# A change to a kernel

A Trainium2 kernel in raw Bass. Each change is traced through the code before it is run; then its result is given, and at the end why.

## The inputs

From the reference program:

~~~python
D_MODEL = 1024
BATCH = 1
SEQ = 512
DEPTH = 2
GRID_W = 64
CTX_LEN = 256
MIX_WIDTH = D_MODEL
F_GROUPS = 4
F_CH = MIX_WIDTH // 2 // F_GROUPS
F_WIDTH = F_GROUPS * F_CH
H_DIFF = 4
DH = MIX_WIDTH // 2 // H_DIFF // 2
DV = 2 * DH
QK_WIDTH = H_DIFF * 2 * DH
ATT_WIDTH = H_DIFF * DV
F0 = 0
Q0 = F0 + F_WIDTH
K0 = Q0 + QK_WIDTH
V0 = K0 + QK_WIDTH
G0 = V0 + ATT_WIDTH
EVEN_IN = G0 + MIX_WIDTH
CONV_WIDTH = MIX_WIDTH
CONV_K = 3
ODD_IN = 4 * CONV_WIDTH
N_EVEN = (DEPTH + 1) // 2
N_ODD = DEPTH // 2
ROPE_BASE = 10000.0
Q_BLOCK = 128
EPS = 1e-6
ATTN_SCALE = DH ** -0.5
HEAD_DIM = 64
A_HEADS = 8
A_KV = 2
B_HEADS = 8
B_KV = 2
C_HEADS = 16
D_FF = 2816
WINDOW = 128
NA_KH = 8
NA_KW = 16
ROPE_THETA = 10000.0
EVEN_IN_2 = (A_HEADS + 2 * A_KV + B_HEADS + 2 * B_KV) * HEAD_DIM
EVEN_OUT = (A_HEADS + B_HEADS) * HEAD_DIM
ODD_IN_2 = 3 * C_HEADS * HEAD_DIM
ODD_OUT = C_HEADS * HEAD_DIM
NEG_INF = -1e30
_drawn_inputs = setup_inputs
def setup_inputs(seed=0):
    out = dict(first_inputs(seed))
    for name, value in second_inputs(seed + 1).items():
        if name != "x":
            out[name + "_2"] = value
    return out
def setup_inputs(seed=0):
    import zlib
    import numpy as np
    out = dict(_drawn_inputs(seed))
    spreads = {}
    factors = {'even_q_norm': 8.0,
     'even_k_norm': 8.0,
     'even_lambda_q1': 8.0,
     'even_subln': 6.927,
     'mix_norm_2': 2.692,
     'a_q_norm_2': 8.0,
     'a_k_norm_2': 8.0,
     'b_sink_2': 64.0,
     'c_rel_bias_2': 7.107}
    for name, (base, spread) in spreads.items():
        noise = np.random.default_rng([zlib.crc32(name.encode()), seed]).standard_normal(out[name].shape)
        drawn = base * np.exp(spread * noise) if base else spread * noise
        out[name] = __import__('jax').numpy.asarray(drawn.astype(out[name].dtype))
    for name, factor in factors.items():
        out[name] = (out[name] * factor).astype(out[name].dtype)
    return out
~~~

## The kernel

This version passes the check below. Parts that the changes do not touch are left out, as marked.

~~~python
import math
from contextlib import ExitStack
import concourse.bass as bass
from concourse import mybir
import numpy as np
P = 128
F32 = mybir.dt.float32
F32R = mybir.dt.float32r
ALU = mybir.AluOpType
ACT = mybir.ActivationFunctionType
AX = mybir.AxisListType
D = 1024
TOK = 512
CTX = 256
KEYS = TOK + CTX
DH = 64
# ... lines 17 to 19 left out
NA_KW = 16
# ... lines 21 to 42 left out
VEC = {}
# ... lines 44 to 47 left out
    VEC[_name] = _c
    _c += _n
NVEC = _c
SCALE = DH ** -0.5
CALLS = []
# ... lines 53 to 65 left out
def chunks_of(j):
    return [k for k in (j - 1, j, j + 1) if 0 <= k < 4]
BAND = [(j, k) for j in range(4) for k in chunks_of(j)]
def build(nc, wstream, vecs, lams, xt, ctxt, cmat, rope, dft, wmask, nmask, nbias, out):
    with ExitStack() as ctx:
# ... lines 71 to 77 left out
        ar = sb("ar", [P, 30720], F32R)
        x = sb("x", [P, KT, TOK])
        vec = sb("vec", [P, NVEC])
        mat = sb("mat", [P, 5, P])
        rt = sb("rt", [P, 4, TOK])
        tb = sb("tb", [P, 8, TOK])
        nb = sb("nb", [P, 5, TOK])
        par = sb("par", [P, 120])
        tiny = sb("tiny", [P, 64])
        still = sb("still", [P, 4])
        c_win = sb("c_win", [P, KT, 15])
        pb = ctx.enter_context(nc.psum_tensor("pb", [P, 8, 512], F32))
        ident, ones, bones, rot_axial, rot_1d = (mat[:, i, :] for i in range(5))
        sq = [nb[:, 0, :], nb[:, 1, :]]
        acc, sd, rstd = nb[:, 2, :], nb[:, 3, :], nb[:, 4, :]
        def area(off, a, b):
            return ar[:, off:off + a * b].rearrange("p (a b) -> p a b", a=a)
        def vcol(name, i=0):
            return vec[:, VEC[name] + i:VEC[name] + i + 1]
        HA = [area(0, KT, KEYS), area(KT * KEYS, KT, KEYS)]
        DFTN = [[area(14336 + 4096 * m + 2048 * s, 4, TOK) for s in range(2)] for m in range(2)]
        FAB = [[area(22528 + 2048 * b + 1024 * s, 4, 256) for s in range(2)] for b in range(2)]
        FU = [[area(26624 + 1024 * b + 512 * s, 1, TOK)[:, 0, :] for s in range(2)] for b in range(2)]
        DFTC = [area(28672 + 256 * s, 1, 256)[:, 0, :] for s in range(2)]
        KA = [area(14336 + 3072 * s, 4, KEYS) for s in range(2)]
        QA = [area(20480 + 2048 * s, 4, TOK) for s in range(2)]
        VA = [area(24576 + 3072 * s, 6, TOK) for s in range(2)]
        PTA = [area(3072 * s, 6, TOK) for s in range(2)]
        YA = [area(6144 + 4096 * s, KT, TOK) for s in range(2)]
        H = [area(4096 * s, KT, TOK) for s in range(2)]
        A_FFN = [area(8192 + JT * TOK * s, JT, TOK) for s in range(2)]
# ... lines 109 to 115 stand in the diff
        O_QK = [[[area(17408 + 2048 * b + 1024 * w + 512 * s, 1, TOK)[:, 0, :] for s in range(2)]
                 for w in range(2)] for b in range(2)]
        O_PT = [[ar[:, 21504 + 13 * P * (2 * b + s):21504 + 13 * P * (2 * b + s + 1)] for s in range(2)]
                for b in range(2)]
        O_P = [tb[:, :, :].rearrange("p a b -> p (a b)")[:, 3 * P * i:3 * P * (i + 1)] for i in range(6)]
        def pt_tiles(u, part):
            h, j = divmod(u, 4)
            k0, n = chunks_of(j)[0], len(chunks_of(j))
            first = j if j < 2 else j - 2
# ... lines 125 to 134 stand in the diff
        s_hi = sem("w_hi_split")
        s_still = sem("still_zero")
        s_split = sem("w_split")
        s_group = sem("groups_multiplied")
        s_ada = sem("ada_groups_multiplied")
        s_ev = sem("banks_evacuated")
        s_ld = {n: sem("loaded_" + n) for n in ("vec", "mat", "x", "ctx", "rope", "dft", "dftc", "x2", "wmask", "lams",
                                                 "nmask")}
# ... lines 143 to 154 left out
        s_vhi, s_vlo, s_vt = sem("v_hi"), sem("v_lo"), sem("v_turned")
# ... lines 156 to 159 left out
        s_zero = sem("band_corners_zeroed")
        s_lam = sem("lambda_exp")
        at = {n: sem("attn_" + n) for n in ("s", "mx", "e", "p", "t", "hi", "lo", "o", "ob", "osq", "oss", "oln", "ors",
                                            "y", "yhi", "ylo")}
        bt = {n: sem("attn2_" + n) for n in ("s", "mx", "e", "es", "r", "p", "t", "hi", "lo", "o", "yhi", "ylo")}
        ct = {n: sem("attn3_" + n) for n in ("s", "mx", "e", "p", "t", "hi", "lo", "o", "yhi", "ylo", "qk_hi", "bm")}
        ht = {n: sem("conv_" + n) for n in ("s", "yhi", "ylo")}
        ft = {n: sem("ffn_" + n) for n in ("s", "a", "ahi", "alo")}
        NORMS = ["n0", "n0c", "n1", "n2", "n3", "n4", "n5", "n6", "n7", "n8"]
        ns = {n: sem(f"norm_{n}") for n in ("sq", "acc", "ss", "ln", "rs", "t", "hi", "lo")}
# ... lines 170 to 177 left out
        FFN_X = {"ffn0": "n2", "ffn1": "n4", "ffn2": "n5", "ffn3": "n7"}
        FFN_NEXT = {"ffn0": "n3", "ffn1": "n5", "ffn2": "n6", "ffn3": "n8"}
        FFN_NUM = {"ffn0": 0, "ffn1": 1, "ffn2": 2, "ffn3": 3}
# ... lines 181 to 197 left out
        def _(sp):
            def free(seg, back, t=0):
# ... lines 200 to 202 left out
                else:
                    sp.wait_ge(s_split, t * RAW + (SPL0[seg] + back + 1))
# ... lines 205 to 219 left out
        def _(pool):
            pool.memset(still[:, :], 0.0).then_inc(s_still, 1)
            pool.wait_ge(s_still, 1)
            def split(g, n, t=0, guard=True):
                j = n % RAW
                pool.wait_ge(s_raw[j], t * 16 + 16 * (g // RAW + 1))
                if guard:
                    pool.wait_ge(s_group, t * RAW + (n - SPLIT + 1))
                pool.tensor_tensor(still[:, 0:1], still[:, 1:2], still[:, 2:3], ALU.add)
                pool.tensor_scalar(w_hi[:, n % SPLIT, :], raw[:, j, :], 1.0, 1.0, ALU.mult, ALU.mult)\
                    .then_inc(s_hi, 1)
                pool.wait_ge(s_hi, t * RAW + (n + 1))
                pool.tensor_tensor(w_lo[:, n % SPLIT, :], raw[:, j, :], w_hi[:, n % SPLIT, :].bitcast(F32),
                                   ALU.subtract).then_inc(s_split, 1)
            masks = rt[:, 0:3, :].rearrange("p a b -> p (a b)")
            biases = rt[:, 2:4, :].rearrange("p a b -> p (a b)")
            def bias_mask(u):
                h, j = divmod(u, 4)
                cs = chunks_of(j)
                n, first, at_mask = P * len(cs), (cs[0] - j + 1) * P, BAND.index((j, cs[0])) * P
                if j == 0:
                    pool.wait_ge(s_nb[h % 2], 16 * (h // 2 + 1))
                if u >= 6:
                    pool.wait_ge(ct["t"], u - 5)
                b0 = 256 + 384 * (h % 2) + first
                pool.tensor_tensor(O_P[u % 6][:, 0:n], biases[:, b0:b0 + n], masks[:, at_mask:at_mask + n],
                                   ALU.add).then_inc(ct["bm"], 1)
            for seg, groups in SEGMENTS:
# ... lines 248 to 268 stand in the diff
                if seg == "odd2_qk":
                    pool.wait_ge(s_ld["nmask"], 16)
                    pool.wait_ge(ns["lo"], norm0("n6", "lo") + KT)
                    for b in range(2):
                        for part in range(2):
                            pool.tensor_scalar(O_PT[b][part][:, 6 * P:7 * P], ident, 0.0, 0.0, ALU.mult, ALU.mult)\
                                .then_inc(s_zero, 1)
                    for i in range(3):
                        split(g0 + i, n0 + i)
# ... lines 278 to 290 left out
        def _(pe):
# ... lines 292 to 395 left out
            def qk_extra(c):
# ... lines 397 to 401 left out
                if roped:
                    seg, m = CALLS[c][:2]
# ... lines 404 to 449 left out
            def scores_a(u, m):
# ... lines 451 to 454 left out
                rows = slice(64 * m, 64 * m + 64)
# ... lines 456 to 506 left out
            two_groups(TILE0["even_out"], SPL0["even_out"], lambda b, k: YA[b][:, k, :],
                       lambda k: pe.wait_ge(at["ylo"], k + 1))
# ... lines 509 to 520 left out
            for m in range(8):
                bank_free(TILE0["odd_out"] + m)
                group(m % 4, SPL0["odd_out"] + m, lambda b, k: YO[b][:, k, :],
                      (lambda k: pe.wait_ge(ht["ylo"], k + 1)) if m == 0 else None)
            def ffn(name):
                n0, t0, norm, i = SPL0[name], TILE0[name], FFN_X[name], FFN_NUM[name]
# ... lines 527 to 544 left out
            for m in range(12):
                tile_no = TILE0["even2"] + m
# ... lines 547 to 549 left out
                        qk_extra(12 + m - 1)
                    if m >= 9:
                        qk_extra(18 + m - 9)
                group(m % 4, SPL0["even2"] + m, lambda b, k: H[b][:, k, :], h_ready("n3") if m == 0 else None,
                      middle=extras)
                if m in (7, 8):
                    pe.wait_ge(s_ev, tile_no)
                    for t in range(4):
# ... lines 558 to 621 stand in the diff
                pe.wait_ge(s_ev, TILE0["odd2_v"])
                for i in range(4):
                    n = SPL0["odd2_v"] + 4 * half + i
                    arrived(n)
                    for kk in range(2):
                        k = 2 * i + kk
                        if half == 0:
                            pe.wait_ge(ns["lo"], norm0("n6", "lo") + k + 1)
                        for t in range(4):
                            for q, (a, b) in enumerate(PASSES):
                                mm = pe.matmul(pb[:, 4 * half + t, :], H[a][:, k, t * P:(t + 1) * P],
# ... lines 633 to 635 left out
            def scores_c(u):
                h, j = divmod(u, 4)
                if u >= 3:
                    pe.wait_ge(ct["mx"], u - 2)
                pe.wait_ge(s_ev, TILE0["odd2_qk"] + 2 * (h // 2) + 2)
                rows = slice(64 * (h % 2), 64 * (h % 2) + 64)
                lo, hi = chunks_of(j)[0], chunks_of(j)[-1] + 1
                qq, kk = O_QK[(h // 2) % 2]
                for i, (a, b) in enumerate(PASSES):
                    mm = pe.matmul(pb[:, C_BANKS[u % 3], 0:(hi - lo) * P], qq[a][rows, j * P:(j + 1) * P],
                                   kk[b][rows, lo * P:hi * P], start=(i == 0), stop=(i == 2))
                mm.then_inc(ct["s"], 1)
            def turn_c(u):
                pe.wait_ge(ct["p"], u + 1)
                if u >= 2:
                    pe.wait_ge(ct["lo"], u - 1)
                for c in range(len(chunks_of(u % 4))):
# ... lines 653 to 658 stand in the diff
                    pe.wait_ge(ct["lo"], 4 * h + 4)
                    if h >= 1:
# ... lines 661 to 667 stand in the diff
                                   start=(c == 0 and i == 0), stop=(c == 3 and i == 2))
                if c == 3:
                    mm.then_inc(ct["o"], 1)
            def qk_piece(n):
                m, piece = divmod(n, 4)
                if piece == 0:
                    pe.wait_ge(s_ev, TILE0["odd2_qk"] + (m - 1 if m > 1 else -4))
                    arrived(SPL0["odd2_qk"] + m)
                for k in (2 * piece, 2 * piece + 1):
                    for i, (a, b) in enumerate(PASSES):
# ... lines 678 to 693 left out
            for m in range(8):
                bank_free(TILE0["odd2_out"] + m)
                group(m % 4, SPL0["odd2_out"] + m, lambda b, k: O_VY[b][:, k, :],
                      (lambda k: pe.wait_ge(ct["ylo"], 2 * k + 2)) if m == 0 else None)
            ffn("ffn3")
        @block.scalar
        def _(act):
            act.dma_start(vec[:, :], vecs).then_inc(s_ld["vec"], 16)
# ... lines 702 to 708 left out
            def norm_rstd(norm, bank=7, n=TOK, dst=rstd):
# ... lines 710 to 715 left out
                act.activation(dst[:, 0:n], sd[:, 0:n], ACT.Exp, scale=-0.5).then_inc(ns["rs"], 1)
            def norm_hi(norm, k, dst, t_in, shift=None):
                act.wait_ge(ns["t"], norm0(norm, "t") + k + 1)
                if shift is None:
                    act.activation(dst, t_in, ACT.Copy).then_inc(ns["hi"], 1)
# ... lines 721 to 812 left out
            for u in range(19):
# ... lines 814 to 816 left out
                if u < 16:
                    for m in range(2):
# ... lines 819 to 821 left out
                        act.activation(pbuf(u)[:, m * KEYS:(m + 1) * KEYS],
                                       pb[:, 4 + 2 * m:6 + 2 * m, :].rearrange("p a b -> p (a b)")[:, 0:KEYS],
                                       ACT.Exp, bias=tiny[:, 16 + 2 * (u % 2) + m:17 + 2 * (u % 2) + m],
                                       accum_out=tiny[:, 20 + 2 * (u % 2) + m:21 + 2 * (u % 2) + m])\
# ... lines 826 to 849 left out
            def next_norm(norm, m, evacuated):
                act.wait_ge(s_ev, evacuated)
                if norm in LATER:
# ... lines 853 to 855 left out
                    act.activation(tile(H[0], m), xtile(m), ACT.Copy, scale=scale).then_inc(ns["hi"], 1)
# ... lines 857 to 861 left out
            def hi_tiles(norm, shift=None, permute=False):
                for k in range(KT):
                    act.wait_ge(ns["t"], norm0(norm, "t") + k + 1)
                    dst, src = H[0][:, k, :], tb[:, k % 2, :]
                    if permute:
                        dst, src = col_order(dst), by_column(src)
                    if shift is None:
                        act.activation(dst, src, ACT.Copy).then_inc(ns["hi"], 1)
                    else:
                        act.activation(dst, src, ACT.Identity, bias=par[:, shift + k:shift + k + 1])\
                            .then_inc(ns["hi"], 1)
            tail("n1", TILE0["even_out"])
            hi_tiles("n1", 56)
            with act.Fori(0, 8) as t:
# ... lines 876 to 878 left out
                act.activation(tile(YO[0], t), tb[:, 6, :], ACT.Copy).then_inc(ht["yhi"], 1)
# ... lines 880 to 894 left out
            dest = {0: E_Q[0][0][:, 0, :], 1: E_Q[0][0][:, 1, :], 2: E_Q[0][0][:, 2, :], 3: E_Q[0][0][:, 3, :],
                    4: E_K[0][0], 5: E_K[1][0], 8: E_Q[1][0][:, 0, :], 9: E_Q[1][0][:, 1, :],
                    10: E_Q[1][0][:, 2, :], 11: E_Q[1][0][:, 3, :]}
            c = 12
            for m in range(12):
                if m not in (6, 7):
                    act.wait_ge(s_group, SPL0["even2"] + m + 1)
                    if CALLS[c][2] is not None:
                        qk_square(c, m % 4)
                    qk_rest(c, dest[m])
# ... lines 905 to 946 stand in the diff
            ffn("ffn1")
            ffn("ffn2")
            hi_tiles("n6", permute=True)
            for half in range(2):
                for t in range(4):
                    act.wait_ge(s_group, SPL0["odd2_v"] + 4 * half + 4)
                    act.activation(O_VY[0][:, 4 * half + 1:4 * half + 5, t * P:(t + 1) * P],
                                   pb[:, 4 * half + t, :].rearrange("p (a b) -> p a b", a=4), ACT.Copy)\
                        .then_inc(s_vhi, 1)
# ... lines 956 to 970 left out
            for u in range(64 + 7):
                if u % 4 == 3 and (u + 5) // 4 < 16:
                    qk_hi((u + 5) // 4)
                if 3 <= u < 67:
# ... lines 975 to 978 left out
                    if v in (0, 4):
                        act.wait_ge(s_zero, 4 + 2 * (v // 4) + 2)
                    cs = len(chunks_of(v % 4))
                    act.activation(pt_tiles(v, 0), pb[:, CT_BANKS[v % 2], 0:cs * P]
                                   .rearrange("p (a b) -> p a b", a=cs), ACT.Copy).then_inc(ct["hi"], 1)
                if u < 64:
                    h, j = divmod(u, 4)
                    p = O_P[u % 6][:, 0:P * len(chunks_of(j))]
                    act.wait_ge(ct["mx"], u + 1)
                    act.activation(p, p, ACT.Exp, bias=tiny[:, 8 + u % 4:9 + u % 4],
                                   accum_out=tiny[:, 12 + u % 4:13 + u % 4]).then_inc(ct["e"], 1)
                    if j == 3 and h + 2 < 16:
                        load_bias(h + 2)
                if u >= 7 and (u - 7) % 4 == 3:
                    h = (u - 7) // 4
                    rows = slice(64 * (h % 2), 64 * (h % 2) + 64)
                    act.wait_ge(ct["o"], h + 1)
                    act.activation(O_VY[0][rows, h // 2, :], pb[rows, 7, :], ACT.Copy).then_inc(ct["yhi"], 1)
# ... lines 997 to 1003 left out
        def _(dve):
            chain = [0]
            def link(ins):
                chain[0] += 1
                ins.then_inc(s_dve, 1)
                dve.wait_ge(s_dve, chain[0])
# ... lines 1010 to 1031 left out
            for which in range(2):
# ... lines 1033 to 1036 left out
                ins = dve.scalar_tensor_tensor(par[:, 16 + 8 * which:24 + 8 * which],
# ... lines 1038 to 1049 left out
                    dve.tensor_tensor(dst_lo, t_buf, dst_hi, ALU.subtract).then_inc(ns["lo"], 1)
# ... lines 1051 to 1078 left out
            for m in range(6):
# ... lines 1080 to 1085 left out
                if 1 <= m < 5:
                    g = m - 1
                    for half in range(2):
                        dve.wait_ge(s_fab_hi, 2 * g + half + 1)
                        dst = [FAB[g % 2][s][:, 2 * half:2 * half + 2, :].rearrange("p a b -> p (a b)")
# ... lines 1091 to 1157 left out
            for u in range(19):
# ... lines 1159 to 1164 left out
                if 1 <= u <= 16:
                    v = u - 1
                    for half in range(2):
                        cols = slice((v % 4) * P, (v % 4) * P + P)
# ... lines 1169 to 1221 left out
            def norm_tiles(norm, scale, shift=None, permute=False):
                dve.wait_ge(ns["rs"], norm0(norm, "rs") + 1)
                for k in range(KT + 1):
                    if k < KT:
                        norm_now(norm, k, x[:, k, :], rstd, scale(k), tb[:, k % 2, :])
                    if k >= 1:
                        q = k - 1
                        lo, hi, t_in = H[1][:, q, :], H[0][:, q, :].bitcast(F32), tb[:, q % 2, :]
                        if permute:
                            lo, hi, t_in = col_order(lo), col_order(hi), by_column(t_in)
# ... lines 1232 to 1239 left out
            with dve.Fori(0, 8) as t:
# ... lines 1241 to 1245 left out
                n0, t0 = SPL0["odd_in"], TILE0["odd_in"]
                dve.wait_ge(s_group, t * 4 + (n0 + 1))
                dve.tensor_copy(tb[:, 0, :], pb[:, 0, :]).then_inc(s_ev, 1)
                dve.wait_ge(s_group, t * 4 + (n0 + 2))
                dve.wait_ge(s_ev, t * 4 + (t0 + 1))
                dve.tensor_tensor(padded[:, 1:TOK + 1], tb[:, 0, :], pb[:, 1, :], ALU.mult).then_inc(s_ev, 1)
# ... lines 1252 to 1257 left out
                dve.wait_ge(s_group, t * 4 + (n0 + 3))
                dve.tensor_tensor(tb[:, 2, :], tb[:, 1, :], pb[:, 2, :], ALU.mult).then_inc(s_ev, 1)
                dve.wait_ge(ht["s"], t + 1)
                dve.wait_ge(s_ev, t * 4 + (t0 + 3))
                dve.tensor_tensor(tb[:, 6, :], tb[:, 2, :], tb[:, 3, :], ALU.mult).then_inc(s_ev, 1)
                dve.wait_ge(ht["yhi"], t + 1)
                dve.tensor_tensor(tile(YO[1], t), tb[:, 6, :], tile(YO[0], t).bitcast(F32), ALU.subtract)\
                    .then_inc(ht["ylo"], 1)
            chain[0] += 8 * LINKS
            tail("n2", "odd_out", 1, SPL0["odd_out"], TILE0["odd_out"], lambda m: par[:, 72 + m:73 + m])
            def ffn(name):
                n0, t0, i = SPL0[name], TILE0[name], FFN_NUM[name]
                dve.wait_ge(ns["rs"], norm0(FFN_X[name], "rs") + 1)
                with dve.Fori(0, JT // 2) as t:
                    for j in range(2):
                        dve.wait_ge(s_group, t * 4 + (n0 + 2 * j + 1))
                        dve.tensor_tensor(tb[:, j, :], pb[:, 2 * j, :], rstd, ALU.mult).then_inc(s_ev, 1)
                        dve.wait_ge(s_group, t * 4 + (n0 + 2 * j + 2))
                        dve.tensor_tensor(tb[:, 4 + j, :], pb[:, 2 * j + 1, :], rstd, ALU.mult).then_inc(s_ev, 1)
# ... lines 1277 to 1287 left out
            dest = {m: [E_Q[0][s][:, m, :] for s in range(2)] for m in range(4)}
            dest.update({4: E_K[0], 5: E_K[1]})
            dest.update({8 + m: [E_Q[1][s][:, m, :] for s in range(2)] for m in range(4)})
            c = 12
            for m in range(12):
                dve.wait_ge(s_group, SPL0["even2"] + m + 1)
                if m in (6, 7):
                    dve.tensor_copy(tb[:, m, :], pb[:, m % 4, :]).then_inc(s_ev, 1)
                else:
                    qk_gain(c, m % 4)
# ... lines 1298 to 1360 stand in the diff
            def qk_lo(m):
                i, w = divmod(m, 2)
                dve.wait_ge(ct["qk_hi"], m + 1)
                dve.scalar_tensor_tensor(O_QK[i % 2][w][1], pb[:, m % 2, :], SCALE if w == 0 else 1.0,
                                         O_QK[i % 2][w][0].bitcast(F32), ALU.mult, ALU.subtract)\
                    .then_inc(s_ev, 1)
            qk_lo(0)
            qk_lo(1)
            for u in range(64 + 7):
                if u % 4 == 3 and (u + 5) // 4 < 16:
                    qk_lo((u + 5) // 4)
                if u < 64:
                    h, j = divmod(u, 4)
                    n = P * len(chunks_of(j))
                    p, mx = O_P[u % 6][:, 0:n], tiny[:, 8 + u % 4:9 + u % 4]
# ... lines 1376 to 1379 left out
                    dve.tensor_scalar(mx, tiny[:, 40 + u % 2:41 + u % 2], -1.0, None, ALU.mult)\
                        .then_inc(ct["mx"], 1)
                if 1 <= u < 65:
# ... lines 1383 to 1387 left out
                    dve.tensor_scalar(p, p, r, None, ALU.mult).then_inc(ct["p"], 1)
                if 3 <= u < 67:
                    v = u - 3
                    cs = len(chunks_of(v % 4))
                    dve.wait_ge(ct["hi"], v + 1)
                    dve.tensor_tensor(pt_tiles(v, 1), pb[:, CT_BANKS[v % 2], 0:cs * P]
                                      .rearrange("p (a b) -> p a b", a=cs), pt_tiles(v, 0).bitcast(F32),
                                      ALU.subtract).then_inc(ct["lo"], 1)
                if u >= 7 and (u - 7) % 4 == 3:
                    h = (u - 7) // 4
                    rows = slice(64 * (h % 2), 64 * (h % 2) + 64)
                    dve.wait_ge(ct["yhi"], h + 1)
                    dve.tensor_tensor(O_VY[1][rows, h // 2, :], pb[rows, 7, :], O_VY[0][rows, h // 2, :].bitcast(F32),
                                      ALU.subtract).then_inc(ct["ylo"], 1)
# ... lines 1402 to 1407 left out
def constants():
    f = np.float32
    ident, ones = np.eye(P, dtype=f), np.ones((P, P), f)
    head = np.kron(np.eye(2, dtype=f), np.ones((DH, DH), f))
# ... lines 1412 to 1421 left out
    half = DH // 2
# ... lines 1423 to 1444 left out
def kernel(**inputs):
# ... lines 1446 to 1487 left out
    def cols(v):
# ... lines 1489 to 1491 left out
    def rows(v):
# ... lines 1493 to 1504 left out
    for cc in range(NA_KW):
        for r in range(ROWS):
            first = 32 + (NA_KW - 1) - NA_KW - cc
# ... lines 1508 to 1522 left out
~~~

## The check

Each version is built for the chip and then run in the instruction-level simulator with its race detector on. The run must end, and the outputs must be finite and agree with the reference within bounds. A version can fail by a data race, a semaphore race, a deadlock, NaN or inf, wrong values, a read of memory that it has not written, or a refusal by the build. The simulator fills memory that was never written with NaN and refuses most reads of bytes that still belong to an earlier tile. The race detector takes semaphore waits and drains, with what follows from them, as order. Queue order serves between TensorE's matmuls and transposes, except in the row-tile case below; on another engine it does not order a compute instruction's write after an earlier compute instruction's read, whatever the distance. It also counts as data races, when nothing orders them, two engines on one PSUM bank and 32-partition quadrant, reads included; two matmuls from different row tiles of one tiling mode into one bank and quadrant; and two Pool instructions in which different Q7 cores both read or both write the same 16 partitions, the cores being counted from each operand's start partition. A wait on an engine's compute instruction covers its earlier compute instructions. Most reads of SBUF or PSUM bytes last written under another tensor's name are refused, padding included.

## Change 1, to the kernel above

~~~diff
--- before.py
+++ after.py
@@ -109,7 +109,8 @@
         YO = [area(8192 + 4096 * s, KT, TOK) for s in range(2)]
         E_Q = [[area(8192 + 6144 * g + 2048 * s, 4, TOK) for s in range(2)] for g in range(2)]
         E_K = [[area(8192 + 6144 * g + 4096 + 512 * s, 1, TOK)[:, 0, :] for s in range(2)] for g in range(2)]
-        E_V = [[area(8192 + 6144 * g + 5120 + 512 * s, 4, P) for s in range(2)] for g in range(2)]
+        E_VP = [[ar[:, o:o + 8 * P].rearrange("p (s k c) -> p s k c", s=2, k=4)
+                 for o in (8192 + 6144 * g + 5120, 20480 + 1024 * g)] for g in range(2)]
         E_PT = [[area(4096 * b + 2048 * s, 4, TOK) for s in range(2)] for b in range(2)]
         Y2 = [area(22528 + 4096 * s, KT, TOK) for s in range(2)]
         O_VY = [area(8192 + 4608 * s, 9, TOK) for s in range(2)]
@@ -125,10 +126,11 @@
             whole = O_PT[h % 2][part][:, first * P:(first + 12) * P].rearrange("p (k c) -> p k c", k=4)
             return whole[:, k0:k0 + n, (j - first) * P:(j - first + 1) * P]
         C_WIN = tb[:, 3, 0:KT * 14].rearrange("p (k c) -> p k c", k=KT)
-        S_BANKS = (4, 5, 0)
+        S_BANKS = ((0, 1), (4, 5))
+        T_BANKS = (3, 6, 7)
         C_BANKS = (4, 5, 3)
         CT_BANKS = (6, 2)
-        P_ROWS = (0, 1, 2, 4)
+        P_ROWS = ((0, 1), (2, 4), (5, 6))
         PASSES = ((0, 0), (0, 1), (1, 0))
         W = (w_hi, w_lo)
         s_raw = [sem(f"raw_loaded{i}") for i in range(RAW)]
@@ -248,21 +250,23 @@
                 if seg.startswith("ada"):
                     continue
                 g0, n0 = RAW0[seg], SPL0[seg]
+                if seg == "even2":
+                    for i in range(groups):
+                        split(g0 + i, n0 + i)
+                        if 2 <= i < 6:
+                            half = E_VP[(i - 2) // 2][i % 2]
+                            pool.memset(half.rearrange("p s k c -> p (s k c)").bitcast(F32), 0.0).then_inc(s_zero, 1)
+                    continue
                 if seg == "even2_out":
                     split(g0, n0)
                     split(g0 + 1, n0 + 1)
-                    for u in range(64):
-                        if u in (34, 38):
-                            b = (u - 34) // 4
-                            pool.wait_ge(bt["o"], 7 + b)
-                            for part in range(2):
-                                pool.tensor_scalar(E_PT[b][part][:, 1, 3 * P:4 * P], ident, 0.0, 0.0, ALU.mult,
-                                                   ALU.mult).then_inc(s_zero, 1)
-                        n = TOK if u < 32 else P * len(chunks_of(u % 4))
-                        p = tb[:, P_ROWS[u % 4], 0:n]
-                        pool.wait_ge(bt["r"], u + 1)
-                        pool.tensor_scalar(p, p, tiny[:, 44 + u % 4:45 + u % 4], 1.0, ALU.mult, ALU.mult)\
-                            .then_inc(bt["p"], 1)
+                    for w in range(32):
+                        n = TOK if w < 16 else P * len(chunks_of(w % 4))
+                        pool.wait_ge(bt["r"], w + 1)
+                        for side in range(2):
+                            p = tb[:, P_ROWS[w % 3][side], 0:n]
+                            pool.tensor_scalar(p, p, tiny[:, 40 + 2 * (w % 4) + side:41 + 2 * (w % 4) + side], 1.0,
+                                               ALU.mult, ALU.mult).then_inc(bt["p"], 1)
                     for i in range(2, groups):
                         split(g0 + i, n0 + i)
                     continue
@@ -558,64 +562,67 @@
                         mm = pe.transpose(pb[:, m - 3, t * P:(t + 1) * P], tb[:, m - 1, t * P:(t + 1) * P], ident)
                     mm.then_inc(s_vt, 1)
             qk_extra(21)
-            def unit_b(u):
-                return u // 32, (u % 32) // 8, (u % 8) // 4, u % 4
-            def scores_b(u):
-                g, i, s, j = unit_b(u)
-                if u >= 3:
-                    pe.wait_ge(bt["e"], u - 2)
-                rows = slice(64 * s, 64 * s + 64)
+            def pair_b(w):
+                return w // 16, (w % 16) // 4, w % 4
+            def scores_b(w):
+                g, i, j = pair_b(w)
+                if w >= 2:
+                    pe.wait_ge(bt["e"], 2 * (w - 2) + 2)
                 lo, hi = (0, 4) if g == 0 else (chunks_of(j)[0], chunks_of(j)[-1] + 1)
                 for q, (a, b) in enumerate(PASSES):
-                    mm = pe.matmul(pb[:, S_BANKS[u % 3], 0:(hi - lo) * P], E_Q[g][a][rows, i, j * P:(j + 1) * P],
-                                   E_K[g][b][rows, lo * P:hi * P], start=(q == 0), stop=(q == 2))
-                mm.then_inc(bt["s"], 1)
-            def turn_b(u):
-                g, i, s, j = unit_b(u)
-                pe.wait_ge(bt["p"], u + 1)
-                if u >= 2:
-                    pe.wait_ge(bt["lo"], u - 1)
-                n = 4 if g == 0 else len(chunks_of(j))
-                for c in range(n):
-                    mm = pe.transpose(pb[:, 6 + u % 2, c * P:(c + 1) * P], tb[:, P_ROWS[u % 4], c * P:(c + 1) * P],
-                                      ident)
-                mm.then_inc(bt["t"], 1)
-            GLOBAL = [(k, 0, 4) for k in range(4)]
-            BANDED = [(1, 0, 4), (0, 0, 2), (2, 1, 4), (3, 2, 4)]
-            def values_b(n):
-                head, c = divmod(n, 4)
-                g = head // 8
-                if c == 0:
-                    pe.wait_ge(bt["lo"], 4 * head + 4)
-                    if head >= 2:
-                        pe.wait_ge(bt["ylo"], head - 1)
-                    if g == 1:
-                        pe.wait_ge(s_zero, 2 * (head % 2) + 2)
-                k, q0, q1 = (BANDED if g else GLOBAL)[c]
-                for q, (a, b) in enumerate(PASSES):
-                    mm = pe.matmul(pb[:, 2 + head % 2, q0 * P:q1 * P], E_V[g][a][:, k, :],
-                                   E_PT[head % 2][b][:, k, q0 * P:q1 * P],
-                                   start=(c == 0 and q == 0), stop=(c == 3 and q == 2))
-                if c == 3:
+                    for side in range(2):
+                        rows = slice(64 * side, 64 * side + 64)
+                        mm = pe.matmul(pb[:, S_BANKS[w % 2][side], 0:(hi - lo) * P],
+                                       E_Q[g][a][rows, i, j * P:(j + 1) * P], E_K[g][b][rows, lo * P:hi * P],
+                                       start=(q == 0), stop=(q == 2))
+                        if q == 2:
+                            mm.then_inc(bt["s"], 1)
+            def turn_b(w):
+                g, i, j = pair_b(w)
+                for side in range(2):
+                    n = 2 * w + side
+                    pe.wait_ge(bt["p"], n + 1)
+                    if n >= 3:
+                        pe.wait_ge(bt["lo"], n - 2)
+                    for c in range(4 if g == 0 else len(chunks_of(j))):
+                        mm = pe.transpose(pb[:, T_BANKS[n % 3], c * P:(c + 1) * P],
+                                          tb[:, P_ROWS[w % 3][side], c * P:(c + 1) * P], ident)
+                    mm.then_inc(bt["t"], 1)
+            GLOBAL = [[(k, 2 * half, 2 * half + 2) for k in range(4)] for half in range(2)]
+            BANDED = [[(1, 0, 2), (0, 0, 2), (2, 1, 2)], [(2, 2, 4), (3, 2, 4), (1, 2, 3)]]
+            def values_b(half, side):
+                head = half // 2
+                g = head // 4
+                pe.wait_ge(bt["lo"], 4 * half + 2 + side + 1)
+                if side == 0 and half % 2 == 0 and head >= 1:
+                    pe.wait_ge(bt["ylo"], head)
+                pieces = (BANDED if g else GLOBAL)[half % 2]
+                for c, (k, q0, q1) in enumerate(pieces):
+                    for q, (a, b) in enumerate(PASSES):
+                        mm = pe.matmul(pb[:, 2, q0 * P:q1 * P], E_VP[g][a][:, side, k, :],
+                                       E_PT[side][b][:, k, q0 * P:q1 * P],
+                                       start=(side == 0 and c == 0 and q == 0),
+                                       stop=(side == 1 and c == len(pieces) - 1 and q == 2))
+                if side == 1:
                     mm.then_inc(bt["o"], 1)
             pe.wait_ge(s_ev, TILE0["even2"] + 12)
-            pe.wait_ge(s_vlo, 4)
+            pe.wait_ge(s_vlo, 6)
             pe.wait_ge(s_qlo, 17)
-            for u in range(64 + 8):
-                if u == 3:
+            for w in range(32 + 4):
+                if w == 1:
                     pe.wait_ge(s_qlo, 22)
-                if u < 64:
-                    scores_b(u)
-                if u >= 8:
-                    values_b(u - 8)
-                if 3 <= u < 67:
-                    turn_b(u - 3)
+                if w < 32:
+                    scores_b(w)
+                if 2 <= w < 34:
+                    turn_b(w - 2)
+                if w >= 4:
+                    values_b((w - 4) // 2, w % 2)
             for m in range(8):
                 bank_free(TILE0["even2_out"] + m)
                 if m == 2:
-                    pe.wait_ge(bt["ylo"], 16)
+                    pe.wait_ge(bt["ylo"], 8)
                 group(m % 4, SPL0["even2_out"] + m, lambda b, k: Y2[b][:, k, :],
-                      (lambda k: pe.wait_ge(bt["ylo"], 2 * k + 2)) if m == 0 else None)
+                      (lambda k: pe.wait_ge(bt["ylo"], k + 1)) if m == 0 else None)
             ffn("ffn1")
             ffn("ffn2")
             for half in range(2):
@@ -653,6 +660,7 @@
                     mm = pe.transpose(pb[:, CT_BANKS[u % 2], c * P:(c + 1) * P], O_P[u % 6][:, c * P:(c + 1) * P],
                                       ident)
                 mm.then_inc(ct["t"], 1)
+            WHOLE = [(1, 0, 4), (0, 0, 2), (2, 1, 4), (3, 2, 4)]
             def values_c(n):
                 h, c = divmod(n, 4)
                 if c == 0:
@@ -661,7 +669,7 @@
                         pe.wait_ge(ct["ylo"], h)
                     if h < 2:
                         pe.wait_ge(s_zero, 4 + 2 * h + 2)
-                k, q0, q1 = BANDED[c]
+                k, q0, q1 = WHOLE[c]
                 for i, (a, b) in enumerate(PASSES):
                     mm = pe.matmul(pb[:, 7, q0 * P:q1 * P], O_VY[a][:, h // 2 + 1, k * P:(k + 1) * P],
                                    O_PT[h % 2][b][:, (3 * k + q0) * P:(3 * k + q1) * P],
@@ -905,42 +913,47 @@
                     c += 1
                 if m in (8, 9):
                     act.wait_ge(s_vt, m - 7)
-                    act.activation(E_V[m - 8][0].rearrange("p a b -> p (a b)"), pb[:, m - 4, :], ACT.Copy)\
-                        .then_inc(s_vhi, 1)
+                    act.wait_ge(s_zero, 2 * (m - 7))
+                    for side in range(2):
+                        cols = slice(64 * side, 64 * side + 64)
+                        act.activation(E_VP[m - 8][0][:, side, :, cols],
+                                       pb[:, m - 4, :].rearrange("p (k c) -> p k c", k=4)[:, :, cols], ACT.Copy)\
+                            .then_inc(s_vhi, 1)
             act.wait_ge(s_qlo, 22)
             act.dma_start(tb[:, 3, 0:3 * P], wmask).then_inc(s_ld["wmask"], 16)
-            for u in range(64 + 8):
-                if 3 <= u < 67:
-                    v = u - 3
-                    head, j = v // 4, v % 4
-                    c0, cs = (0, 4) if v < 32 else (chunks_of(j)[0], len(chunks_of(j)))
-                    act.wait_ge(bt["t"], v + 1)
-                    if j == 0 and head >= 2:
-                        act.wait_ge(bt["o"], head - 1)
-                    act.activation(E_PT[head % 2][0][:, c0:c0 + cs, j * P:(j + 1) * P],
-                                   pb[:, 6 + v % 2, 0:cs * P].rearrange("p (a b) -> p a b", a=cs),
-                                   ACT.Copy).then_inc(bt["hi"], 1)
-                if u < 64:
-                    g, j = u // 32, u % 4
+            for w in range(32 + 5):
+                if w >= 8 and w % 4 == 0:
+                    head = (w - 8) // 4
+                    act.wait_ge(bt["o"], 2 * head + 2)
+                    act.activation(Y2[0][:, head, :], pb[:, 2, :], ACT.Copy).then_inc(bt["yhi"], 1)
+                if 2 <= w < 34:
+                    v = w - 2
+                    j = v % 4
+                    c0, cs = (0, 4) if v < 16 else (chunks_of(j)[0], len(chunks_of(j)))
+                    if v % 2 == 0 and v >= 4:
+                        act.wait_ge(bt["o"], v // 2 - 1)
+                    for side in range(2):
+                        n = 2 * v + side
+                        act.wait_ge(bt["t"], n + 1)
+                        act.activation(E_PT[side][0][:, c0:c0 + cs, j * P:(j + 1) * P],
+                                       pb[:, T_BANKS[n % 3], 0:cs * P].rearrange("p (a b) -> p a b", a=cs),
+                                       ACT.Copy).then_inc(bt["hi"], 1)
+                if w < 32:
+                    g, j = w // 16, w % 4
                     n = TOK if g == 0 else P * len(chunks_of(j))
-                    p = tb[:, P_ROWS[u % 4], 0:n]
-                    act.wait_ge(bt["mx"], u + 1)
-                    if u >= 4:
-                        act.wait_ge(bt["t"], u - 3)
-                    act.activation(p, pb[:, S_BANKS[u % 3], 0:n] if g == 0 else p, ACT.Exp,
-                                   bias=tiny[:, 8 + u % 4:9 + u % 4],
-                                   accum_out=tiny[:, 12 + u % 4:13 + u % 4]).then_inc(bt["e"], 1)
+                    act.wait_ge(bt["mx"], w + 1)
+                    if w >= 3:
+                        act.wait_ge(bt["t"], 2 * (w - 3) + 2)
+                    for side in range(2):
+                        p, col = tb[:, P_ROWS[w % 3][side], 0:n], 2 * (w % 4) + side
+                        act.activation(p, pb[:, S_BANKS[w % 2][side], 0:n] if g == 0 else p, ACT.Exp,
+                                       bias=tiny[:, 8 + col:9 + col], accum_out=tiny[:, 16 + col:17 + col])\
+                            .then_inc(bt["e"], 1)
                     if g == 1:
-                        h = 4 * ((u // 4) % 2) + (u % 32) // 8
-                        act.activation(tiny[:, 24 + u % 4:25 + u % 4], tiny[:, 8 + u % 4:9 + u % 4], ACT.Exp,
-                                       bias=vcol("sink", h)).then_inc(bt["es"], 1)
-                if u >= 8 and (u - 8) % 4 == 3:
-                    head = (u - 8) // 4
-                    g, i, s = head // 8, (head % 8) // 2, head % 2
-                    rows = slice(64 * s, 64 * s + 64)
-                    act.wait_ge(bt["o"], head + 1)
-                    act.activation(Y2[0][rows, 4 * g + i, :], pb[rows, 2 + head % 2, :], ACT.Copy)\
-                        .then_inc(bt["yhi"], 1)
+                        for side in range(2):
+                            h, col = 4 * side + (w % 16) // 4, 2 * (w % 4) + side
+                            act.activation(tiny[:, 24 + col:25 + col], tiny[:, 8 + col:9 + col], ACT.Exp,
+                                           bias=vcol("sink", h)).then_inc(bt["es"], 1)
             tail("n4", TILE0["even2_out"])
             act.dma_start(rt[:, 0:3, :].rearrange("p a b -> p (a b)")[:, 0:1280], nmask)\
                 .then_inc(s_ld["nmask"], 16)
@@ -1298,63 +1311,71 @@
                     qk_done(c, TILE0["even2"] + m + 1, *dest[m])
                     c += 1
                 if m in (8, 9):
-                    dve.wait_ge(s_vhi, 6 + m - 7)
-                    dve.tensor_tensor(E_V[m - 8][1].rearrange("p a b -> p (a b)"), pb[:, m - 4, :],
-                                      E_V[m - 8][0].rearrange("p a b -> p (a b)").bitcast(F32), ALU.subtract)\
-                        .then_inc(s_vlo, 1)
+                    for side in range(2):
+                        cols = slice(64 * side, 64 * side + 64)
+                        dve.wait_ge(s_vhi, 6 + 2 * (m - 8) + 2)
+                        dve.tensor_tensor(E_VP[m - 8][1][:, side, :, cols],
+                                          pb[:, m - 4, :].rearrange("p (k c) -> p k c", k=4)[:, :, cols],
+                                          E_VP[m - 8][0][:, side, :, cols].bitcast(F32), ALU.subtract)\
+                            .then_inc(s_vlo, 1)
             wm = tb[:, 3, 0:3 * P]
-            for u in range(64 + 8):
-                if u < 64:
-                    g, j = u // 32, u % 4
-                    mx = tiny[:, 8 + u % 4:9 + u % 4]
-                    dve.wait_ge(bt["s"], u + 1)
+            minus_sink = tiny[:, 48:56].rearrange("p (s i) -> p s i", s=2)
+            link(dve.tensor_scalar(tiny[:, 48:56], vec[:, VEC["sink"]:VEC["sink"] + 8], -1.0, None, ALU.mult))
+            for w in range(32 + 5):
+                if 1 <= w < 33:
+                    v = w - 1
+                    c = 2 * (v % 4)
+                    dve.wait_ge(bt["e"], 2 * v + 2)
+                    total = tiny[:, 16 + c:18 + c]
+                    if v >= 16:
+                        dve.wait_ge(bt["es"], 2 * (v - 16) + 2)
+                        b = 36 + 2 * (v % 2)
+                        link(dve.tensor_tensor(tiny[:, b:b + 2], total, tiny[:, 24 + c:26 + c], ALU.add))
+                        total = tiny[:, b:b + 2]
+                    dve.reciprocal(tiny[:, 40 + c:42 + c], total).then_inc(bt["r"], 1)
+                if w < 32:
+                    g, i, j, c = w // 16, (w % 16) // 4, w % 4, 2 * (w % 4)
+                    dve.wait_ge(bt["s"], 2 * w + 2)
+                    s0, s1 = S_BANKS[w % 2]
                     if g == 0:
-                        dve.tensor_reduce(mx, pb[:, S_BANKS[u % 3], :], AX.X, ALU.max, negate=True)\
+                        dve.tensor_reduce(tiny[:, 8 + c:10 + c], pb[:, s0:s1 + 1, :], AX.X, ALU.max, negate=True)\
                             .then_inc(bt["mx"], 1)
                     else:
                         cs = chunks_of(j)
                         n, first = P * len(cs), (cs[0] - j + 1) * P
-                        if u == 32:
+                        if w == 16:
                             dve.wait_ge(s_ld["wmask"], 16)
-                        dve.wait_ge(bt["t"], u - 3)
-                        link(dve.tensor_tensor_reduce(tb[:, P_ROWS[u % 4], 0:n], pb[:, S_BANKS[u % 3], 0:n],
-                                                      wm[:, first:first + n], 1.0, -3.0e38, ALU.add, ALU.max,
-                                                      tiny[:, 40 + u % 2:41 + u % 2]))
-                        h = 4 * ((u // 4) % 2) + (u % 32) // 8
-                        dve.tensor_scalar(mx, tiny[:, 40 + u % 2:41 + u % 2], vcol("sink", h), -1.0, ALU.max,
-                                          ALU.mult).then_inc(bt["mx"], 1)
-                if 1 <= u < 65:
-                    v = u - 1
-                    dve.wait_ge(bt["e"], v + 1)
-                    total = tiny[:, 12 + v % 4:13 + v % 4]
-                    if v >= 32:
-                        dve.wait_ge(bt["es"], v - 31)
-                        link(dve.tensor_tensor(tiny[:, 42 + v % 2:43 + v % 2], total, tiny[:, 24 + v % 4:25 + v % 4], ALU.add))
-                        total = tiny[:, 42 + v % 2:43 + v % 2]
-                    dve.reciprocal(tiny[:, 44 + v % 4:45 + v % 4], total).then_inc(bt["r"], 1)
-                if 3 <= u < 67:
-                    v = u - 3
-                    head, j = v // 4, v % 4
-                    c0, cs = (0, 4) if v < 32 else (chunks_of(j)[0], len(chunks_of(j)))
-                    dst = [E_PT[head % 2][s][:, c0:c0 + cs, j * P:(j + 1) * P] for s in range(2)]
-                    dve.wait_ge(bt["hi"], v + 1)
-                    dve.tensor_tensor(dst[1], pb[:, 6 + v % 2, 0:cs * P].rearrange("p (a b) -> p a b", a=cs),
-                                      dst[0].bitcast(F32), ALU.subtract).then_inc(bt["lo"], 1)
-                if u >= 8 and (u - 8) % 4 == 3:
-                    head = (u - 8) // 4
-                    g, i, s = head // 8, (head % 8) // 2, head % 2
-                    rows = slice(64 * s, 64 * s + 64)
+                        dve.wait_ge(bt["t"], 2 * (w - 3) + 2)
+                        b = 32 + 2 * (w % 2)
+                        for side in range(2):
+                            link(dve.tensor_tensor_reduce(tb[:, P_ROWS[w % 3][side], 0:n],
+                                                          pb[:, S_BANKS[w % 2][side], 0:n], wm[:, first:first + n],
+                                                          1.0, -3.0e38, ALU.add, ALU.max,
+                                                          tiny[:, b + side:b + side + 1]))
+                        dve.scalar_tensor_tensor(tiny[:, 8 + c:10 + c], tiny[:, b:b + 2], -1.0, minus_sink[:, :, i],
+                                                 ALU.mult, ALU.min).then_inc(bt["mx"], 1)
+                if w >= 8 and w % 4 == 0:
+                    head = (w - 8) // 4
                     dve.wait_ge(bt["yhi"], head + 1)
-                    dve.tensor_tensor(Y2[1][rows, 4 * g + i, :], pb[rows, 2 + head % 2, :],
-                                      Y2[0][rows, 4 * g + i, :].bitcast(F32), ALU.subtract)\
-                        .then_inc(bt["ylo"], 1)
+                    dve.tensor_tensor(Y2[1][:, head, :], pb[:, 2, :], Y2[0][:, head, :].bitcast(F32),
+                                      ALU.subtract).then_inc(bt["ylo"], 1)
+                if 2 <= w < 34:
+                    v = w - 2
+                    j = v % 4
+                    c0, cs = (0, 4) if v < 16 else (chunks_of(j)[0], len(chunks_of(j)))
+                    for side in range(2):
+                        n = 2 * v + side
+                        dst = [E_PT[side][part][:, c0:c0 + cs, j * P:(j + 1) * P] for part in range(2)]
+                        dve.wait_ge(bt["hi"], n + 1)
+                        dve.tensor_tensor(dst[1], pb[:, T_BANKS[n % 3], 0:cs * P].rearrange("p (a b) -> p a b", a=cs),
+                                          dst[0].bitcast(F32), ALU.subtract).then_inc(bt["lo"], 1)
             tail("n4", "even2_out", 1, SPL0["even2_out"], TILE0["even2_out"], lambda m: 1.0)
             ffn("ffn1")
             ffn("ffn2")
             norm_tiles("n6", lambda k: vcol("mix_g", 8 + k), permute=True)
             for half in range(2):
                 for t in range(4):
-                    dve.wait_ge(s_vhi, 8 + 4 * half + t + 1)
+                    dve.wait_ge(s_vhi, 10 + 4 * half + t + 1)
                     dst = [O_VY[s][:, 4 * half + 1:4 * half + 5, t * P:(t + 1) * P] for s in range(2)]
                     dve.tensor_tensor(dst[1], pb[:, 4 * half + t, :].rearrange("p (a b) -> p a b", a=4),
                                       dst[0].bitcast(F32), ALU.subtract).then_inc(s_ev, 1)
~~~

### Trace

1. Inventory in diff order.
   - `E_VP` replaces `E_V`: `ar` 13312–14336 and 20480–21504 for g=0, 19456–20480 and 21504–22528 for g=1.
   - Constants: `S_BANKS` ((0,1),(4,5)), `T_BANKS` (3,6,7), `P_ROWS` three pairs of `tb` rows.
   - Pool: four memsets in even2 on `s_zero`; the `E_PT` zeroing goes; 32 pairs are scaled.
   - PE: paired scores, turns on three banks, values summed into bank 2; `bt`, `s_vlo`, `WHOLE`.
   - ACT: V hi halves, exp, sink exp, Y2 hi.
   - DVE: V lo halves, `tiny` columns 8–55, maxima, reciprocals, Y2 lo; the later `s_vhi` base becomes 10.

2. Does `E_VP` overlap live data? `E_Q[0]` is 8192–12288, `E_K[0]` 12288–13312, `E_Q[1]` 14336–18432, `E_K[1]` 18432–19456, and `Y2` starts at 22528. The four 1024-column pieces fill exactly the gaps. `ar` does not grow.

3. Can a memset hit ffn0's `A_FFN` while PE reads it? The first memset follows `split(g0+2, n0+2)`, whose guard is `s_group >= n0+2-SPLIT+1`. `SPLIT` is in left-out lines; for 2 or 3 this is at least n0, so every ffn0 group is complete. The form `2 <= i` and the two splits taken ahead in even2_out fit 2. PE's reads followed the ACT and DVE writes, so those are covered too.

4. `s_zero` counts: i=2,3 clear both parts of g=0, i=4,5 those of g=1. ACT waits `2*(m-7)`, which is 2 at m=8 and 4 at m=9. DVE writes part 1 after `s_vhi`, hence after the memset. The total stays 4, so `4 + 2*h + 2` in odd2 keeps its meaning. The removed block also gave 4. There is no cycle, because the memsets need only groups up to m=3.

5. Is the memset legal and seen by the reader? The Pool writes SBUF through an F32 view of the same tensor, contiguous, all partitions. Matmul reads it as F32R; zero has the same bits in both. The older code made zeros by `tensor_scalar` into an F32R view. The Trainium skill does not say whether the build demands an F32R producer, so a residual doubt remains.

6. V counters: six earlier `s_vhi`, then two per m. DVE waits 8 at m=8 and 10 at m=9, matching. `s_vlo` ends at 2+4=6, the PE wait. Odd2 waits start at 10+1. ACT and DVE on bank 4 are ordered, since DVE waits for both halves.

7. Values arithmetic. Side 0's stationary columns 64–127 are zero and side 1's 0–63 are zero, so the sum in bank 2 gives both heads in their rows. For half 0, `start` falls on side 0, c=0, covering columns 0–255; later passes accumulate. Half 1's `start` clears the bank's bits but not its data, as the PSUM page says, and half 0 is finished by then. BANDED half 0 covers chunks 1, 0 for queries 0, 1 and chunk 2 for query 1; half 1 covers 2, 3 for queries 2, 3 and chunk 1 for query 2. These match `chunks_of`, and the first piece spans the half. No unwritten corner of `E_PT` is read, so the removed zeroing is not missed.

8. `E_PT` reuse: half h needs n=4h and 4h+2 for side 0, so `lo >= 4h+3`; side 1 needs 4h+4. Overwriting at v=4 waits `o >= 1`, at v=30 `o >= 14`: half v//2-2, the one with the same columns. DVE follows through `hi`.

9. Score banks: pair w waits `e >= 2(w-2)+2`, so the exp and the preceding maximum are over. Side 0 always uses banks 0/4 and side 1 banks 1/5, so different row tiles never share a bank. First use of 0,1 follows `s_ev` 12; 4,5 follow `s_vlo` 6 and, at w=1, `s_qlo` 22. Turn banks: n waits `lo >= n-2`, freeing n-3. n=63 uses bank 3 and its lo (64) is awaited by `values_b(15, 1)`, before m=3 of even2_out.

10. Could the loops deadlock? At w=8 ACT first waits `o >= 2`, given by PE at w=7 (half 1, side 1). That needs lo 8, from DVE at w=5. PE at w=8 issues scores 8, turn 6 (lo >= 11, DVE w=7), then half 2, which waits `ylo >= 1`; DVE gives it at w=8 after the maximum, which needs only scores 8. ACT's hi of v=6 waits `o >= 2`, met. For w=16 DVE waits t 28, turn 13, done at PE w=15. At w=36, head 7 waits o 16, given at PE w=35. Every wait looks back.

11. `tb` rows: pair w reuses pair w-3's rows after `t >= 2(w-3)+2`, on ACT and on DVE for g=1. Row 6 once held V; its transpose is covered by `s_vt`, and ACT waits `s_qlo` 22 before writing. Row 3 stays the mask.

12. `tiny` hazards: maxima 8–15, sums 16–23, sink exps 24–31, band maxima 32–35, totals 36–39, reciprocals 40–47, sinks 48–55. Reciprocal v overwrites v-4, read by Pool; DVE had waited hi of pair v-2, which follows t and p. Totals at 36–39 are rewritten two trips later; the `link` waits of the next band maxima cover the reciprocal's read. Band maxima at 32–35 are covered by the next trip's add link. Maxima reuse follows e and es of w-1. Whether left-out lines keep something lasting in the newly used columns cannot be seen.

13. Sink maths: `min(-max, -sink)` equals the old negated maximum; `minus_sink[:, :, i]` picks 48+4s+i, head 4*side+i, and the sink exp uses the same h. `tensor_reduce` over `[P,2,512]` along X gives `[P,2]`. Shapes agree, and the one `tiny` write ahead of the loop is linked.

14. Y2: head = w//4 = 4g+i as before, now all rows; eight `ylo` steps match `k + 1` and the m==2 wait of 8. `WHOLE` replaces `BANDED` for odd2 with the same tuples.

15. Weighing: no printed line yields a fault. The riskiest access is the `E_VP` memset over ffn0's memory, closed by the guard `s_group >= n - SPLIT + 1`. Left over are the F32 memset feeding an F32R matmul and unseen `tiny` columns. The forecast is a pass.

Verdict before the run: it passes the check (chance of passing: 75 in 100).

### Result

The version passed the check. It also gave the right result on a Trainium2 chip.

## Why change 1 passed

A near version failed with a data race:

~~~text
PsumBankConflict: PSUM bank conflict (core 0): DVE READ(pb) and the earlier Activation READ(pb) both use PSUM bank 4, partitions 0-31, and nothing orders them: the earlier instruction is Activation instruction #349 and engine DVE is only synchronized with Activation instructions through #348.
Prior Instruction I-10446 : ACT Activation out=[dt.float32r@ar_set+13888:[[30720, 128], [128, 4], [1, 64]]] in=[dt.float32@pb_set+2112:[[4096, 128], [128, 4], [1, 64]], 0, 1, 0] func=ActivationFunctionType.Copy  update:S[v_hi]++1
[cut]
~~~

From that version to this one:

~~~diff
--- before.py
+++ after.py
@@ -1314,5 +1314,5 @@
                     for side in range(2):
                         cols = slice(64 * side, 64 * side + 64)
-                        dve.wait_ge(s_vhi, 6 + 2 * (m - 8) + side + 1)
+                        dve.wait_ge(s_vhi, 6 + 2 * (m - 8) + 2)
                         dve.tensor_tensor(E_VP[m - 8][1][:, side, :, cols],
                                           pb[:, m - 4, :].rearrange("p (k c) -> p k c", k=4)[:, :, cols],
~~~

The riskiest place is the V split. ACT now copies PSUM bank 4 (bank 5 at m=9) into `E_VP` in two side copies, each with `.then_inc(s_vhi, 1)`, and DVE reads the same bank for the low parts. Disjoint columns do not help: the message and the Trainium skill's PSUM page both count two engines on one bank and quadrant, reads included.

DVE's `dve.wait_ge(s_vhi, 6 + 2 * (m - 8) + 2)` asks for 8 at m=8 and 10 at m=9, so both side copies have finished before either DVE read.

The near version had `+ side + 1`, asking for only 7 before side 0's subtraction. The message names the ACT read left unordered: it writes `ar` at 13888 = 13312 + 512 + 64 and reads `pb` at 2112 = 4 * 512 + 64, which is side 1 at m=8. DVE was synchronized only through #348, side 0's copy, while #349 could still be reading. The DVE instruction is not named; it is likely side 0's `tensor_tensor`. That side's own data was ready, so only the bank was at stake.

The skill's PSUM page says such an overlap on the chip raises `PSUM_COLLISION`, with readers mostly getting wrong data; the near version on a chip is not run.

The trace in hindsight. The forecast was right. Step 6 decided it: it counted waits of 8 and 10 against two `s_vhi` increments per m and closed the bank hazard because DVE waits for both halves. The pass settles step 5's doubt about a float32 memset feeding a float32r matmul, as far as this build goes, and step 12's doubt about left-out users of the new `tiny` columns, as far as the checked outputs show. Step 3 rested on a `SPLIT` that stands in left-out lines.

To carry over. When one PSUM evacuation is split into column pieces shared by two engines, check that the second engine waits for every piece the first reads from that bank and quadrant that nothing else orders against its own read, not only for the piece whose data it uses.
